# Start-up reorder: SSM parameter path ahead of the input normalisation, and C transposes ahead of the u products

A Trainium2 kernel in raw Bass, reviewed for correctness before it was run.

## The reference

~~~python
import math
import jax, jax.numpy as jnp
from jax import lax
import numpy as np
D_MODEL = 1024
BATCH = 1
SEQ = 512
DEPTH = 1
SSM_WIDTH = D_MODEL // 2
SSM_GROUP = 16
SSM_GROUPS = SSM_WIDTH // SSM_GROUP
SSM_STATE = 64
DT_MIN = 1e-3
DT_MAX = 1e-1
MLA_HEADS = 8
MLA_NOPE = 64
MLA_ROPE = 32
MLA_V = 64
MLA_Q_LORA = 384
MLA_KV_LORA = 256
ROPE_THETA = 10000.0
Q_BLOCK = 128
N_BRANCHES = 2
IN_SPLITS = [SSM_WIDTH,
             SSM_WIDTH + MLA_Q_LORA,
             SSM_WIDTH + MLA_Q_LORA + MLA_KV_LORA,
             SSM_WIDTH + MLA_Q_LORA + MLA_KV_LORA + MLA_ROPE]
IN_WIDTH = SSM_WIDTH + MLA_Q_LORA + MLA_KV_LORA + MLA_ROPE + N_BRANCHES * D_MODEL
MEM_TOKENS = 256
MEM_HEADS = 4
MEM_HEAD_DIM = D_MODEL // MEM_HEADS
PEER_HEADS = 8
PEER_N_KEYS = 128
PEER_EXPERTS = PEER_N_KEYS * PEER_N_KEYS
PEER_KEY_DIM = 256
PEER_HALF = PEER_KEY_DIM // 2
PEER_TOPK = 16
PEER_TOKEN_BLOCK = 128
NORM_EPS = 1e-6
kernel_name = "hybrid_s5_mla_peer_encoder"
def rms_norm(x, g):
    xf = x.astype(jnp.float32)
    y = xf * lax.rsqrt(jnp.mean(xf * xf, axis=-1, keepdims=True) + NORM_EPS)
    return (y * g.astype(jnp.float32)).astype(x.dtype)
def rope_tables(positions):
    inv_freq = 1.0 / (ROPE_THETA ** (jnp.arange(0, MLA_ROPE, 2, dtype=jnp.float32) / MLA_ROPE))
    ang = positions.astype(jnp.float32)[..., None] * inv_freq
    return jnp.cos(ang), jnp.sin(ang)
def apply_rope(t, cos, sin):
    t1, t2 = jnp.split(t, 2, axis=-1)
    cos = cos.astype(t.dtype)
    sin = sin.astype(t.dtype)
    return jnp.concatenate([t1 * cos - t2 * sin, t2 * cos + t1 * sin], axis=-1)
def _complex_linear_combine(left, right):
    ar1, ai1, br1, bi1 = left
    ar2, ai2, br2, bi2 = right
    ar = ar2 * ar1 - ai2 * ai1
    ai = ar2 * ai1 + ai2 * ar1
    br = ar2 * br1 - ai2 * bi1 + br2
    bi = ar2 * bi1 + ai2 * br1 + bi2
    return (ar, ai, br, bi)
def s5_direction(u, lam_re, lam_im, log_dt, b_re, b_im, c_re, c_im, reverse):
    f32 = jnp.float32
    lam_re = lam_re.astype(f32); lam_im = lam_im.astype(f32)
    dt = jnp.exp(log_dt.astype(f32))[:, None]
    mag = jnp.exp(lam_re * dt)
    ar = mag * jnp.cos(lam_im * dt)
    ai = mag * jnp.sin(lam_im * dt)
    nr = ar - 1.0
    den = lam_re * lam_re + lam_im * lam_im
    fr = (nr * lam_re + ai * lam_im) / den
    fi = (ai * lam_re - nr * lam_im) / den
    b_re = b_re.astype(f32); b_im = b_im.astype(f32)
    bb_re = fr[..., None] * b_re - fi[..., None] * b_im
    bb_im = fr[..., None] * b_im + fi[..., None] * b_re
    bu_re = jnp.einsum('blgc,gpc->blgp', u, bb_re)
    bu_im = jnp.einsum('blgc,gpc->blgp', u, bb_im)
    L = u.shape[1]
    a_re = jnp.broadcast_to(ar[None, None], (1, L) + ar.shape)
    a_im = jnp.broadcast_to(ai[None, None], (1, L) + ai.shape)
    _, _, s_re, s_im = lax.associative_scan(
        _complex_linear_combine, (a_re, a_im, bu_re, bu_im), reverse=reverse, axis=1)
    return (jnp.einsum('blgp,gcp->blgc', s_re, c_re.astype(f32))
            - jnp.einsum('blgp,gcp->blgc', s_im, c_im.astype(f32)))
def mla_attention(q_nope, q_rope, k_nope, k_rope, v):
    Bsz, L, H, _ = q_nope.shape
    nb = L // Q_BLOCK
    scale = (MLA_NOPE + MLA_ROPE) ** -0.5
    def to_blocks(t):
        return jnp.moveaxis(t.reshape((Bsz, nb, Q_BLOCK) + t.shape[2:]), 1, 0)
    def block(qs):
        qn, qr = qs
        s = (jnp.einsum('bqhd,bkhd->bhqk', qn, k_nope, preferred_element_type=jnp.float32)
             + jnp.einsum('bqhr,bkr->bhqk', qr, k_rope, preferred_element_type=jnp.float32)) * scale
        p = jax.nn.softmax(s, axis=-1).astype(v.dtype)
        return jnp.einsum('bhqk,bkhd->bqhd', p, v)
    o = lax.map(block, (to_blocks(q_nope), to_blocks(q_rope)))
    return jnp.moveaxis(o, 0, 1).reshape(Bsz, L, H * MLA_V)
def mixer_block(xn, cos, sin, w_in, b_gate, lam_re, lam_im, log_dt, b_re, b_im, c_re, c_im,
                d_skip, w_ssm_glu, g_q_lora, w_uq, g_kv_lora, w_ukv, w_mla_o, w_out):
    Bsz, L, _ = xn.shape
    proj = xn @ w_in
    u_ssm, c_q, c_kv, k_rope, gate_logits = jnp.split(proj, IN_SPLITS, axis=-1)
    u = u_ssm.reshape(Bsz, L, SSM_GROUPS, SSM_GROUP).astype(jnp.float32)
    y = (s5_direction(u, lam_re[0], lam_im[0], log_dt[0], b_re[0], b_im[0], c_re[0], c_im[0], False)
         + s5_direction(u, lam_re[1], lam_im[1], log_dt[1], b_re[1], b_im[1], c_re[1], c_im[1], True))
    y = y.reshape(Bsz, L, SSM_WIDTH) + d_skip.astype(jnp.float32) * u_ssm.astype(jnp.float32)
    y = jax.nn.gelu(y).astype(xn.dtype)
    glu_val, glu_gate = jnp.split(y @ w_ssm_glu, 2, axis=-1)
    branch_ssm = glu_val * jax.nn.sigmoid(glu_gate)
    c_q = rms_norm(c_q, g_q_lora)
    q = (c_q @ w_uq).reshape(Bsz, L, MLA_HEADS, MLA_NOPE + MLA_ROPE)
    q_nope = q[..., :MLA_NOPE]
    q_rope = apply_rope(q[..., MLA_NOPE:], cos[:, :, None], sin[:, :, None])
    c_kv = rms_norm(c_kv, g_kv_lora)
    kv = (c_kv @ w_ukv).reshape(Bsz, L, MLA_HEADS, MLA_NOPE + MLA_V)
    k_nope = kv[..., :MLA_NOPE]
    v = kv[..., MLA_NOPE:]
    k_rope = apply_rope(k_rope, cos, sin)
    branch_mla = mla_attention(q_nope, q_rope, k_nope, k_rope, v) @ w_mla_o
    gates = jax.nn.sigmoid((gate_logits + b_gate).astype(jnp.float32)).astype(xn.dtype)
    g_ssm, g_mla = jnp.split(gates, N_BRANCHES, axis=-1)
    return (g_ssm * branch_ssm + g_mla * branch_mla) @ w_out
def memory_cross_attention(hn, memn, w_q, w_kv, w_o):
    Bsz, L, _ = hn.shape
    M = memn.shape[1]
    q = (hn @ w_q).reshape(Bsz, L, MEM_HEADS, MEM_HEAD_DIM)
    k, v = jnp.split(memn @ w_kv, 2, axis=-1)
    k = k.reshape(Bsz, M, MEM_HEADS, MEM_HEAD_DIM)
    v = v.reshape(Bsz, M, MEM_HEADS, MEM_HEAD_DIM)
    s = jnp.einsum('blhd,bmhd->bhlm', q, k, preferred_element_type=jnp.float32) * (MEM_HEAD_DIM ** -0.5)
    p = jax.nn.softmax(s, axis=-1).astype(v.dtype)
    o = jnp.einsum('bhlm,bmhd->blhd', p, v).reshape(Bsz, L, D_MODEL)
    return o @ w_o
def peer_ffn(hn, w_q, sub_keys, u_emb, v_emb):
    Bsz, L, D = hn.shape
    tokens = hn.reshape(-1, PEER_TOKEN_BLOCK, D)
    def block(xc):
        T = xc.shape[0]
        q = (xc @ w_q).reshape(T, PEER_HEADS, 2, PEER_HALF)
        s = jnp.einsum('thsd,hsnd->thsn', q, sub_keys, preferred_element_type=jnp.float32)
        s1, i1 = lax.top_k(s[:, :, 0], PEER_TOPK)
        s2, i2 = lax.top_k(s[:, :, 1], PEER_TOPK)
        cand_s = (s1[..., :, None] + s2[..., None, :]).reshape(T, PEER_HEADS, PEER_TOPK * PEER_TOPK)
        cand_i = (i1[..., :, None] * PEER_N_KEYS + i2[..., None, :]).reshape(T, PEER_HEADS, PEER_TOPK * PEER_TOPK)
        top_s, pos = lax.top_k(cand_s, PEER_TOPK)
        idx = jnp.take_along_axis(cand_i, pos, axis=-1)
        gate = jax.nn.softmax(top_s, axis=-1)
        u = jnp.take(u_emb, idx, axis=0)
        act = jax.nn.gelu(jnp.einsum('thkd,td->thk', u, xc).astype(jnp.float32))
        vv = jnp.take(v_emb, idx, axis=0)
        return jnp.einsum('thk,thkd->td', (gate * act).astype(vv.dtype), vv)
    return lax.map(block, tokens).reshape(Bsz, L, D)
def setup_inputs(seed: int = 0) -> dict:
    key = jax.random.key(seed)
    ks = iter(jax.random.split(key, 48))
    def nrm(shape, std):
        return std * jax.random.normal(next(ks), shape, jnp.float32)
    def gain(shape):
        return 1.0 + nrm(shape, 0.02)
    G, P, Cg = SSM_GROUPS, SSM_STATE, SSM_GROUP
    x = nrm((BATCH, SEQ, D_MODEL), 1.0)
    mem = nrm((BATCH, MEM_TOKENS, D_MODEL), 1.0)
    positions = jnp.broadcast_to(jnp.arange(SEQ, dtype=jnp.int32)[None, :], (BATCH, SEQ))
    g_mix = gain((DEPTH, D_MODEL))
    w_in = nrm((DEPTH, D_MODEL, IN_WIDTH), D_MODEL ** -0.5)
    b_gate = nrm((DEPTH, N_BRANCHES * D_MODEL), 0.02)
    ssm_lam_re = -0.5 + nrm((DEPTH, 2, G, P), 0.01)
    ssm_lam_im = math.pi * jnp.arange(P, dtype=jnp.float32) + nrm((DEPTH, 2, G, P), 0.01)
    ssm_log_dt = jax.random.uniform(next(ks), (DEPTH, 2, G), jnp.float32,
                                    math.log(DT_MIN), math.log(DT_MAX))
    ssm_b_re = nrm((DEPTH, 2, G, P, Cg), (2 * Cg) ** -0.5)
    ssm_b_im = nrm((DEPTH, 2, G, P, Cg), (2 * Cg) ** -0.5)
    ssm_c_re = nrm((DEPTH, 2, G, Cg, P), P ** -0.5)
    ssm_c_im = nrm((DEPTH, 2, G, Cg, P), P ** -0.5)
    ssm_d = nrm((DEPTH, SSM_WIDTH), 1.0)
    w_ssm_glu = nrm((DEPTH, SSM_WIDTH, 2 * D_MODEL), SSM_WIDTH ** -0.5)
    g_q_lora = gain((DEPTH, MLA_Q_LORA))
    w_uq = nrm((DEPTH, MLA_Q_LORA, MLA_HEADS * (MLA_NOPE + MLA_ROPE)), MLA_Q_LORA ** -0.5)
    g_kv_lora = gain((DEPTH, MLA_KV_LORA))
    w_ukv = nrm((DEPTH, MLA_KV_LORA, MLA_HEADS * (MLA_NOPE + MLA_V)), MLA_KV_LORA ** -0.5)
    w_mla_o = nrm((DEPTH, MLA_HEADS * MLA_V, D_MODEL), (MLA_HEADS * MLA_V) ** -0.5)
    w_out = nrm((DEPTH, D_MODEL, D_MODEL), D_MODEL ** -0.5)
    g_mem_q = gain((DEPTH, D_MODEL))
    g_mem_kv = gain((DEPTH, D_MODEL))
    w_mem_q = nrm((DEPTH, D_MODEL, D_MODEL), D_MODEL ** -0.5)
    w_mem_kv = nrm((DEPTH, D_MODEL, 2 * D_MODEL), D_MODEL ** -0.5)
    w_mem_o = nrm((DEPTH, D_MODEL, D_MODEL), D_MODEL ** -0.5)
    g_peer = gain((DEPTH, D_MODEL))
    w_peer_q = nrm((DEPTH, D_MODEL, PEER_HEADS * PEER_KEY_DIM), D_MODEL ** -0.5)
    peer_sub_keys = nrm((DEPTH, PEER_HEADS, 2, PEER_N_KEYS, PEER_HALF), PEER_HALF ** -0.5)
    peer_u = nrm((DEPTH, PEER_EXPERTS, D_MODEL), D_MODEL ** -0.5)
    peer_v = nrm((DEPTH, PEER_EXPERTS, D_MODEL), PEER_HEADS ** -0.5)
    g_final = gain((D_MODEL,))
    return {"x": x, "mem": mem, "positions": positions, "g_mix": g_mix, "w_in": w_in,
            "b_gate": b_gate, "ssm_lam_re": ssm_lam_re, "ssm_lam_im": ssm_lam_im,
            "ssm_log_dt": ssm_log_dt, "ssm_b_re": ssm_b_re, "ssm_b_im": ssm_b_im,
            "ssm_c_re": ssm_c_re, "ssm_c_im": ssm_c_im, "ssm_d": ssm_d, "w_ssm_glu": w_ssm_glu,
            "g_q_lora": g_q_lora, "w_uq": w_uq, "g_kv_lora": g_kv_lora, "w_ukv": w_ukv,
            "w_mla_o": w_mla_o, "w_out": w_out, "g_mem_q": g_mem_q, "g_mem_kv": g_mem_kv,
            "w_mem_q": w_mem_q, "w_mem_kv": w_mem_kv, "w_mem_o": w_mem_o, "g_peer": g_peer,
            "w_peer_q": w_peer_q, "peer_sub_keys": peer_sub_keys, "peer_u": peer_u,
            "peer_v": peer_v, "g_final": g_final}
def reference(x, mem, positions, g_mix, w_in, b_gate, ssm_lam_re, ssm_lam_im, ssm_log_dt,
              ssm_b_re, ssm_b_im, ssm_c_re, ssm_c_im, ssm_d, w_ssm_glu, g_q_lora, w_uq,
              g_kv_lora, w_ukv, w_mla_o, w_out, g_mem_q, g_mem_kv, w_mem_q, w_mem_kv, w_mem_o,
              g_peer, w_peer_q, peer_sub_keys, peer_u, peer_v, g_final):
    cos, sin = rope_tables(positions)
    h = x
    for l in range(DEPTH):
        h = h + mixer_block(rms_norm(h, g_mix[l]), cos, sin, w_in[l], b_gate[l],
                            ssm_lam_re[l], ssm_lam_im[l], ssm_log_dt[l], ssm_b_re[l], ssm_b_im[l],
                            ssm_c_re[l], ssm_c_im[l], ssm_d[l], w_ssm_glu[l], g_q_lora[l], w_uq[l],
                            g_kv_lora[l], w_ukv[l], w_mla_o[l], w_out[l])
        h = h + memory_cross_attention(rms_norm(h, g_mem_q[l]), rms_norm(mem, g_mem_kv[l]),
                                       w_mem_q[l], w_mem_kv[l], w_mem_o[l])
        h = h + peer_ffn(rms_norm(h, g_peer[l]), w_peer_q[l], peer_sub_keys[l], peer_u[l], peer_v[l])
    return rms_norm(h, g_final)
_drawn_inputs = setup_inputs
def setup_inputs(seed=0):
    import zlib
    import numpy as np
    out = dict(_drawn_inputs(seed))
    spreads = {}
    factors = {'g_mix': 4.445,
     'b_gate': 8.0,
     'ssm_lam_re': 64.0,
     'g_q_lora': 8.0,
     'g_kv_lora': 7.101,
     'g_mem_q': 6.92,
     'g_mem_kv': 5.505,
     'g_final': 7.659,
     'g_peer': 8.0}
    for name, (base, spread) in spreads.items():
        noise = np.random.default_rng([zlib.crc32(name.encode()), seed]).standard_normal(out[name].shape)
        drawn = base * np.exp(spread * noise) if base else spread * noise
        out[name] = __import__('jax').numpy.asarray(drawn.astype(out[name].dtype))
    for name, factor in factors.items():
        out[name] = (out[name] * factor).astype(out[name].dtype)
    return out
~~~

## The kernel before

This version passed the check below.

Parts that the change does not touch are left out, as marked.

~~~python
import math
from contextlib import ExitStack
import numpy as np
import concourse.bass as bass
import concourse.mybir as mybir
F32 = mybir.dt.float32
F32R = mybir.dt.float32r
I32 = mybir.dt.int32
U32 = mybir.dt.uint32
ALU = mybir.AluOpType
ACT = mybir.ActivationFunctionType
AX = mybir.AxisListType
P = 128
T, D = 512, 1024
NT, KD = T // P, D // P
EPS = 1e-6
SW, G, CG = 512, 32, 16
CH = P // CG
M = T // CH
LAGS = 2 * CH - 1
GB = 8
NB = G // GB
NH, NOPE, ROPE, HV = 8, 64, 32, 64
QL, KVL = 384, 256
QD = NOPE + ROPE
MT, MH, MD = 256, 4, 256
PH, NK, KH, TOPK = 8, 128, 128, 16
NHS = 2 * PH
NG = NT * PH
VEC = {}
# ... lines 31 to 35 left out
NVEC = _at
C_ID, C_IOTA, C_ROPE = 0, P, P + 16
NCONST = C_ROPE + 4
NEG = -3.0e38
TWO_PI = 2 * math.pi
PI_HI = 6.28125
PI_MID = round((TWO_PI - PI_HI) * 2 ** 20) / 2 ** 20
PI_LO = TWO_PI - PI_HI - PI_MID
ROUND = 1.5 * 2 ** 23
PI_CLAMP = 3.1415925
SLOTS = 3
TOPK_STEPS = 25
SLAB = 2048
URING, VRING = 8, TOPK
DRING = 8
def host_constants():
    c = np.zeros((P, NCONST), np.float32)
    c[:, C_ID:C_ID + P] = np.eye(P, dtype=np.float32)
    c[:, C_IOTA:C_IOTA + 16] = np.arange(16, dtype=np.float32)
    freq = 1.0 / (np.float32(10000.0) ** (np.arange(0, ROPE, 2, dtype=np.float32) / np.float32(ROPE)))
    c[:, C_ROPE] = freq.astype(np.float32)[np.arange(P) % 16]
    cos_rows = slice(64, 96)
    c[cos_rows, C_ROPE + 1] = 0.25
    c[cos_rows, C_ROPE + 2] = math.pi / 2
    c[:, C_ROPE + 3] = 1.0
    c[96:112, C_ROPE + 3] = -1.0
    return c
LATENT_JOBS = [(("cq", 0), 0, 0), (("cq", 1), 0, 128), (("cq", 2), 1, 0),
               (("ckv", 0), 1, 128), (("ckv", 1), 2, 0), (("kr",), 2, 128)]
def psum_jobs():
    j = [("vec",), ("par",)]
    j += [("xT", k) for k in range(KD)]
    j += [("u", q) for q in range(4)] + [("C", 0), ("C", 1)]
    j += [("uT", q) for q in range(G // 4)]
    def latents(n):
        return [key for key, _, _ in LATENT_JOBS[2 * n:2 * n + 2]]
    def prep(b):
        return [("bT", b, r, s) for r in range(2) for s in range(2)] + [("D", b, s) for s in range(NB)]
    j += latents(0) + prep(0) + [("X", 0, 0), ("X", 0, 1)]
    for b in range(NB):
        if b + 1 < NB:
            j += latents(b + 1) + prep(b + 1) + [("X", b + 1, 0), ("X", b + 1, 1)]
        else:
            j += [("kvn",), ("qn",)]
        j += [("Y", b)]
    j += [("yt", q) for q in range(G // 4)] + [("yT", f) for f in range(4)]
    j += [("V", kt) for kt in range(NT)] + [("Q", 0), ("K", 0)]
    for i in range(NH * NT + 3):
        h, qt = divmod(i, NT)
        if i < NH * NT:
            j.append(("S", i))
# ... lines 87 to 135 left out
def encoder_layer(nc, x, mem, positions, g_mix, w_in, b_gate, ssm_lam_re, ssm_lam_im, ssm_log_dt,
# ... lines 137 to 140 left out
    with ctx:
        def sb(name, *shape, dt=F32):
            return ctx.enter_context(nc.sbuf_tensor(name, list(shape), dt))
        def sem(name):
            return ctx.enter_context(nc.semaphore(name))
# ... lines 146 to 152 left out
        H = sb("H", P, NT, D)
        def shared(name, n, alias):
            with nc.sbuf_tensor(name, [P, n], F32) as plain:
# ... lines 156 to 159 left out
        FT = FTm[:, :].rearrange("p (k t) -> p k t", k=KD)
# ... lines 161 to 173 left out
        U = reg(0, G, M)
        cqT, ckvT = reg(2048, 3, T), reg(3584, 2, T)
        VB = [reg(4608, GB, CH, CG), reg(5632, GB, CH, CG)]
        bb = [reg(6656, G, CG), reg(7168, G, CG)]
        Cc = [reg(7680, G, CG), reg(8192, G, CG)]
        EXT = [reg(8704, GB, LAGS, CG), reg(10624, GB, LAGS, CG)]
        Wtmp = reg(27456, NB, CH, CG)
        BT = [reg(12544, GB, P), reg(13568, GB, P)]
# ... lines 182 to 184 left out
        Z = [reg(18688, GB * M), reg(19200, GB * M)]
# ... lines 186 to 206 left out
        V = reg(7680, NT, NH * HV)
        OTs = [reg(9728, 4, T, base=Rr), reg(26368, 4, T, base=Rr)]
        posb = reg(11776, T).bitcast(I32)
        TAB = reg(12288, T)
        tA, tB, tC = reg(12800, T), reg(13312, T), reg(13824, T)
        QT = [reg(14336, T), reg(14848, T)]
        KT = [reg(at, T) for at in (15360, 15872, 24576, 25088)]
        Pm = [reg(16384, T), reg(16896, T)]
        PT = [reg(17408, NT, T), reg(19456, NT, T)]
# ... lines 216 to 230 left out
        SC = reg(1024, NT, 2, NK)
# ... lines 232 to 255 left out
        ps = [ctx.enter_context(nc.psum_tensor(f"bank{i}", [P, 512], F32)) for i in range(8)]
# ... lines 257 to 295 left out
        def await_full(eng, key):
            b, n = place[key]
            eng.wait_ge(filled[b], n + 1)
            return ps[b]
        def empty(key):
            return drained[place[key][0]]
        def await_drained(eng, key):
# ... lines 303 to 380 left out
        def await_place(eng, no):
            key, _, whole = units[no]
            if no == 0:
                return
            if key == ("out", 0):
                await_full(eng, ("gm", KD - 1))
            elif whole != units[no - 1][2] or key == ("out", 1):
                await_full(eng, units[no - 1 - (key == ("out", 1))][1][-1])
            elif no >= 2:
                await_full(eng, units[no - 2][1][-1])
        qw = slab(("pq", 0), 8, 256)
        Ub = [slabs[:, D * i:D * i + D] for i in range(2 * SLOTS)
              if i // 2 != slab_no[("pq", 0)] % SLOTS] + [WS[:, D * i:D * i + D] for i in range(4)]
        assert len(Ub) == URING
        block = ctx.enter_context(nc.Block())
        @block.sync
        def _(sp):
            sp.dma_start(cst[:, :], consts).then_inc(d_cst, 16)
            for t in range(NT):
                sp.dma_start(xn[:, t, :], x[0, P * t:P * t + P, :]).then_inc(d_x[t], 16)
            for name, w in (("g_mix", g_mix), ("g_mem_q", g_mem_q), ("g_mem_kv", g_mem_kv),
                            ("g_peer", g_peer), ("b_gate", b_gate), ("g_q_lora", g_q_lora),
                            ("g_kv_lora", g_kv_lora)):
                lo, n = VEC[name]
                sp.dma_start(vecrow[lo:lo + n, :], w[0].rearrange("(k p) -> k p", p=P)).then_inc(d_vec, 16)
            for i, w in enumerate((ssm_lam_re, ssm_lam_im)):
                sp.dma_start(parrow[i].rearrange("g (d p) -> g d p", d=2),
                             w[0].rearrange("d g p -> g d p")).then_inc(d_par, 16)
            sp.dma_start(dtrow, ssm_log_dt[0].rearrange("d g -> g d"), allow_slow_non_contiguous=True).then_inc(d_par, 16)
            sp.dma_start(drow[:, 0:CG], ssm_d[0].rearrange("(g c) -> g c", g=G)).then_inc(d_par, 16)
            def load_slab(n):
                key = plan[n][0]
                if n >= SLOTS:
                    last = plan[n - SLOTS][1]
                    if last[0] == "split":
                        sp.wait_ge(w_lo, unit_no[last[1:]] + 1)
                    else:
                        await_full(sp, last)
                for dst, src in slab_parts(key):
                    sp.dma_start(dst, src).then_inc(slab_in[n % SLOTS], 16)
            for n in range(SLOTS):
                load_slab(n)
            for n in range(SLOTS, 5):
                load_slab(n)
            for q in range(NB):
                await_drained(sp, ("D", q, NB - 1))
                if q:
                    await_full(sp, ("Y", q - 1))
                for s in range(CH):
                    sp.dma_start(DTm[CG * s:CG * s + CG, :, :],
                                 lags[:, :, CH - 1 - s:2 * CH - 1 - s, :].rearrange("p g l c -> p g (l c)")
                                 ).then_inc(d_within, 16)
                if q == 0:
                    load_slab(5)
            await_full(sp, ("Y", NB - 1))
            for k in range(3):
                src = w_uq[P * k:P * k + P, :].rearrange("p (h n) -> p h n", h=NH)
                sp.dma_start(wuq[:, k, :, 0:QD], src).then_inc(d_wuq, 16)
                sp.dma_start(wuq[:, k, :, QD:QD + 16], src[:, :, NOPE + 16:QD]).then_inc(d_wuq, 16)
                sp.dma_start(wuq[:, k, :, QD + 16:P], src[:, :, NOPE:NOPE + 16]).then_inc(d_wuq, 16)
            sp.dma_start(posb, positions[0].partition_broadcast(P)).then_inc(d_pos, 16)
            sp.dma_start(H[:, :, :], x[0].rearrange("(t p) d -> p t d", p=P)).then_inc(d_res, 16)
            for n in range(6, len(plan)):
                if plan[n][0] == ("mk", 0):
                    sp.wait_ge(mix_done, KD)
                    sp.dma_start(memx, mem[0].rearrange("(t p) d -> p t d", p=P)).then_inc(d_mem, 16)
                    sp.dma_start(keyraw, peer_sub_keys[0].rearrange("h s n d -> n (h s) d")).then_inc(d_key, 16)
                load_slab(n)
            await_full(sp, ("mo", 3, 1))
            sp.dma_start(gprow, g_peer[0].partition_broadcast(P)).then_inc(d_grow, 16)
            sp.dma_start(gfrow, g_final.partition_broadcast(P)).then_inc(d_grow, 16)
            for h in range(1, PH):
                sp.wait_ge(q_filled, h * 2)
                sp.dma_start(qw, rows(w_peer_q, h * 256, h * 256 + 256)).then_inc(qw_in, 16)
            for t in range(NT):
                sp.wait_ge(final_done, t + 1)
                sp.dma_start(out[0, P * t:P * t + P, :], xn[:, t, :]).then_inc(d_out, 16)
            sp.wait_ge(d_out, 16 * NT)
        NORMS = (NT, 2, NT, NT, NT)
        before = [sum(NORMS[:k]) for k in range(6)]
        PARTS = [(0, (0, 1, 2, 3)), (1, (0, 1)), (2, (0, 1)), (2, (2, 3)), (3, (0,)), (3, (1, 2, 3))]
# ... lines 462 to 464 left out
        def _(act):
            own = [0]
            def settle(ins):
                own[0] += 1
                ins.then_inc(c_act, 1)
                act.wait_ge(c_act, own[0])
            def copy_out(key, dst, src, scale=1.0):
                act.activation(dst, src, ACT.Copy, scale=scale).then_inc(empty(key), 1)
            def squares(part, src, scratch, kind=None):
                k, tiles = PARTS[part]
                for t in tiles:
                    if part == 0:
                        act.wait_ge(d_x[t], 16)
                    if kind:
                        for n in range(4):
                            await_drained(act, (kind, n, t // 2))
                    settle(act.activation(scratch, src[:, t, :], ACT.Square, accum_out=sumsq(k, t)))
                act.sem_inc(sq_done, 1)
                act.wait_ge(var_done, part + 1)
                lo, hi = 16 * k + tiles[0], 16 * k + tiles[-1] + 1
                act.activation(stat[:, 8 + lo:8 + hi], stat[:, 4 + lo:4 + hi], ACT.Sqrt).then_inc(std_done, 1)
            def high(key, dst, src, scale=1.0):
                act.activation(dst, src, ACT.Copy, scale=scale).then_inc(x_hi, 1)
            def split(no):
                if no >= len(units):
                    return
                src, (hi, lo) = unit(units[no][0])
                await_slab(act, unit_slab(units[no][0]))
                await_place(act, no)
                act.activation(hi, src, ACT.Copy).then_inc(w_hi, 1)
            def features(name, key, dst, width, parts=False):
                for k in range(KD):
                    b = await_full(act, (key, k))
                    c = VEC[name][0] + k
                    (high if parts else copy_out)((key, k), dst[:, k, :], b[:, 0:width], scale=vec[:, c:c + 1])
            squares(0, xn, FT[:, 0:2, :].rearrange("p k t -> p (k t)"))
            act.wait_ge(d_par, 64)
            settle(act.activation(dtrow, dtrow, ACT.Exp))
            for d in range(2):
                settle(act.activation(parrow[2][:, 64 * d:64 * d + 64],
                                      dtrow[:, d:d + 1].to_broadcast([G, 64]), ACT.Copy))
            act.activation(parrow[3].rearrange("g (j c) -> g j c", j=CH),
                           drow[:, 0:CG].unsqueeze(1).to_broadcast([G, CH, CG]), ACT.Copy).then_inc(par_rows, 1)
            await_drained(act, ("vec",))
            for k in range(0, KD, 2):
                b = await_full(act, ("xT", k))
                c = VEC["g_mix"][0] + k
                copy_out(("xT", k), FT[:, k, :], b[:, :], scale=vec[:, c:c + 1])
            act.wait_ge(args_done, 1)
            act.activation(sm[:, 6, :], sm[:, 4, :], ACT.Exp).then_inc(trig_done, 1)
            act.activation(sm[:, 12, :], sm[:, 4, :], ACT.Exp, scale=float(CH)).then_inc(trig_done, 1)
            act.activation(sm[:, 7:9, :], sm[:, 10:12, :], ACT.Sin).then_inc(trig_done, 1)
            for q in range(4):
                b = await_full(act, ("u", q))
                copy_out(("u", q), ustage[:, :, q, :], b[:, :].rearrange("p (g c) -> p g c", g=G))
            for r in range(2):
                b = await_full(act, ("C", r))
                copy_out(("C", r), Cc[r].rearrange("p g c -> p (g c)"), b[:, :])
            for q in range(G // 4):
                b = await_full(act, ("uT", q))
                src = b[0:64, :].rearrange("p (g m j) -> p g j m", g=4, j=2)
                settle(act.activation(U[0:64, 4 * q:4 * q + 4, :], src[:, :, 0, :], ACT.Copy))
                copy_out(("uT", q), U[64:128, 4 * q:4 * q + 4, :], src[:, :, 1, :])
            def latent(key):
                dst = krT if key == ("kr",) else (cqT if key[0] == "cq" else ckvT)[:, key[1], :]
                b = await_full(act, key)
                copy_out(key, dst, b[:, :])
            def windows(q):
                act.wait_ge(w_done, q + 1)
                act.wait_ge(zeros_set, 1)
                if q:
                    await_full(act, ("D", q - 1, NB - 1))
                for r, c in enumerate((Cc[0], negC)):
                    w = Wst[q][r]
                    act.activation(EXT[r][:, :, CH - 1, :], c[:, GB * q:GB * q + GB, :], ACT.Copy).then_inc(ext_done, 1)
                    act.activation(EXT[r][0:64, :, CH:, :].rearrange("p g j c -> p g (j c)"),
# ... lines 541 to 543 left out
            def block_prep(q):
                if q:
                    await_full(act, ("X", q - 1, 1))
                for r in range(2):
                    for s in range(2):
                        b = await_full(act, ("bT", q, r, s))
                        copy_out(("bT", q, r, s), BT[r][:, 4 * s:4 * s + 4, :].rearrange("p g n -> p (g n)"), b[:, :])
                if q:
                    act.wait_ge(d_within, 16 * CH * q)
# ... lines 553 to 580 left out
            gelu(NB - 1)
            act.wait_ge(s_done, 4 * NB)
            for q in range(G // 4):
                b = await_full(act, ("yt", q))
                for g in range(4):
                    ins = act.activation(ytok[:, :, 64 * q + 16 * g:64 * q + 16 * g + 16],
                                         b[0:M, P * g:P * g + P].rearrange("p (j c) -> p j c", j=CH), ACT.Copy)
                ins.then_inc(empty(("yt", q)), 1)
            for f in range(4):
                b = await_full(act, ("yT", f))
                high(("yT", f), yTs[0][:, f, :].rearrange("p (m j) -> p j m", j=CH),
                     b[:, :].rearrange("p (j m) -> p j m", j=CH))
            act.wait_ge(rope_arg, 1)
            act.activation(TAB, tA, ACT.Sin).then_inc(rope_sin, 1)
            for kt in range(NT):
                b = await_full(act, ("V", kt))
                copy_out(("V", kt), V[:, kt, :], b[:, :])
            def head_in(h):
# ... lines 599 to 602 left out
                if h % 2 == 0:
# ... lines 604 to 607 left out
                    copy_out(("K", h), KT[(h + 1) % 4][0:64, :], b[64:128, :])
            def exponentials(i, key, width, bufs, negs, scale, base, tkey):
                b = await_full(act, (key, i))
                act.wait_ge(negs, i + 1)
                if i >= 2:
                    await_full(act, (tkey, i - 2))
                act.activation(bufs[i % 2], b[:, 0:width], ACT.Exp, scale=scale,
                               bias=stat[:, base + i % 4:base + i % 4 + 1],
                               accum_out=stat[:, base + 4 + i % 4:base + 5 + i % 4]).then_inc(empty((key, i)), 1)
            head_in(0)
            for i in range(NH * NT + 3):
# ... lines 619 to 634 left out
                if i % 4 == 0 and 4 <= i <= 16:
                    for f in range(4):
                        await_full(act, ("yT", f))
                    k = 2 * (i // 4 - 1)
                    act.activation(FTs[0][:, k:k + 2, :], FT[:, k:k + 2, :], ACT.Copy).then_inc(f_hi, 1)
                if i == 20:
                    split(0)
                if i == 24:
                    split(1)
            for i in range(KD):
# ... lines 645 to 647 left out
                for n, kind in enumerate(("gs", "gm")):
                    b = await_full(act, (kind, i))
                    c = VEC["b_gate"][0] + KD * n + i
                    act.activation(s[1 + n], b[:, :], ACT.Sigmoid,
                                   bias=vec[:, c:c + 1]).then_inc(empty((kind, i)), 1)
                    split(4 * i + 2 + n)
                b = await_full(act, ("gate", i))
                act.activation(s[0], b[:, :], ACT.Sigmoid).then_inc(empty(("gate", i)), 1)
                split(4 * i + 4)
                split(4 * i + 5)
# ... lines 658 to 694 left out
            for half in range(2):
                b = await_full(act, ("p0", half))
                for n in range(4):
                    c = VEC["g_peer"][0] + 4 * half + n
                    ins = act.activation(FT[:, 4 * half + n, 0:P], b[:, P * n:P * n + P], ACT.Copy, scale=vec[:, c:c + 1])
                ins.then_inc(empty(("p0", half)), 1)
            for s in range(2):
                b = await_full(act, ("q0", s))
# ... lines 703 to 713 left out
            def gate_exponentials(g):
                act.wait_ge(gates_neg, g + 1)
                act.activation(ex, cv, ACT.Exp, bias=nmx, accum_out=esum).then_inc(gates_exp, 1)
            def gelu_of(g):
                act.wait_ge(dots, (g + 1) * TOPK)
                act.activation(gel, act_row, ACT.Gelu_apprx_tanh).then_inc(gelu_done, 1)
            def diagonals(g, t, first=False, slots=range(TOPK)):
                act.wait_ge(w_ready, g + 1)
                for s in slots:
                    if not first or s >= DRING:
                        act.wait_ge(v_summed, g * TOPK + (s - DRING + 1))
                    act.activation(diag[s % DRING], ident, ACT.Copy,
                                   scale=wgt[t % 2][:, s:s + 1]).then_inc(diag_done, 1)
            def head(h, first=False, last=False):
                for t in range(NT):
# ... lines 729 to 757 left out
        def _(dve):
# ... lines 759 to 768 left out
            highs = [0]
            def low(key, dst, src, hi, scale=None):
                highs[0] += 1
                dve.wait_ge(x_hi, highs[0])
                if scale is None:
                    ins = dve.tensor_tensor(dst, src, hi, ALU.subtract)
                else:
                    ins = dve.scalar_tensor_tensor(dst, src, scale, hi, ALU.mult, ALU.subtract)
                ins.then_inc(empty(key), 1)
            def low_features(name, key, parts, width):
                for k in range(KD):
# ... lines 780 to 782 left out
            def split(no):
# ... lines 784 to 789 left out
                dve.tensor_tensor(lo, src, hi, ALU.subtract).then_inc(w_lo, 1)
            def normalise(part, src, dst):
                k, tiles = PARTS[part]
                lo, hi = 16 * k + tiles[0], 16 * k + tiles[-1] + 1
                dve.wait_ge(sq_done, part + 1)
                dve.tensor_scalar(stat[:, 4 + lo:4 + hi], stat[:, lo:hi], 1.0 / D, EPS,
                                  ALU.mult, ALU.add).then_inc(var_done, 1)
                dve.wait_ge(std_done, part + 1)
                step(dve.reciprocal(stat[:, 12 + lo:12 + hi], stat[:, 8 + lo:8 + hi]))
                for t in tiles:
                    c = stat[:, 16 * k + 12 + t:16 * k + 13 + t]
                    dve.tensor_scalar(dst[:, t, :], src[:, t, :], c, None, ALU.mult).then_inc(xn_done, 1)
            def reduce_turns(src, dst, n, turn=0.0, angle=0.0):
                step(dve.tensor_scalar(n, src, 1.0 / TWO_PI, turn, ALU.mult, ALU.add))
                step(dve.tensor_scalar(n, n, ROUND, -ROUND, ALU.add, ALU.add))
                step(dve.scalar_tensor_tensor(dst, n, -PI_HI, src, ALU.mult, ALU.add))
                step(dve.scalar_tensor_tensor(dst, n, -PI_MID, dst, ALU.mult, ALU.add))
                step(dve.scalar_tensor_tensor(dst, n, -PI_LO, dst, ALU.mult, ALU.add))
                step(dve.tensor_scalar(dst, dst, angle, PI_CLAMP, ALU.add, ALU.min))
                step(dve.tensor_scalar(dst, dst, -PI_CLAMP, None, ALU.max))
            for t in range(NT):
                dve.wait_ge(d_x[t], 16)
            normalise(0, xn, xn)
            b = await_full(dve, ("vec",))
            dve.tensor_copy(vec[:, :], b[:, 0:NVEC]).then_inc(empty(("vec",)), 1)
            b = await_full(dve, ("par",))
            dve.tensor_copy(sm[:, 0:4, :].rearrange("p a g -> p (a g)"), b[:, 0:4 * G]).then_inc(empty(("par",)), 1)
            await_drained(dve, ("par",))
            lre, lim, dt, dsk = (sm[:, i, :] for i in range(4))
            tt(sm[:, 4, :], lre, dt, ALU.mult)
            tt(sm[:, 5, :], lim, dt, ALU.mult)
            reduce_turns(sm[:, 5, :], sm[:, 10, :], sm[:, 9, :], 0.25, math.pi / 2)
            reduce_turns(sm[:, 5, :], sm[:, 11, :], sm[:, 9, :])
            dve.sem_inc(args_done, 1)
            for k in range(1, KD, 2):
                b = await_full(dve, ("xT", k))
                c = VEC["g_mix"][0] + k
                dve.tensor_scalar(FT[:, k, :], b[:, :], vec[:, c:c + 1], None, ALU.mult).then_inc(empty(("xT", k)), 1)
            dve.wait_ge(trig_done, 3)
            mag, co, si = sm[:, 6, :], sm[:, 7, :], sm[:, 8, :]
            def pw(r, k):
                return sm[:, 16 + 9 * r + k, :]
            step(dve.memset(pw(0, 0), 1.0))
            step(dve.memset(pw(1, 0), 0.0))
            tt(pw(0, 1), mag, co, ALU.mult)
            tt(pw(1, 1), mag, si, ALU.mult)
            def cmul(o, a, b, tmp):
                tt(tmp[0], a[0], b[0], ALU.mult)
                tt(tmp[1], a[1], b[1], ALU.mult)
                tt(o[0], tmp[0], tmp[1], ALU.subtract)
                tt(tmp[0], a[0], b[1], ALU.mult)
                tt(tmp[1], a[1], b[0], ALU.mult)
                tt(o[1], tmp[0], tmp[1], ALU.add)
# ... lines 843 to 870 left out
            tt(sm[:, 85, :], sm[:, 85, :], sm[:, 81, :], ALU.mult)
            dve.wait_ge(d_ssm, 16 * 8)
            fr, fi = (sm[:, 84 + r, :].unsqueeze(2).to_broadcast([P, G, CG]) for r in range(2))
            tg = [t.rearrange("p (g c) -> p g c", g=G) for t in t4]
# ... lines 875 to 896 left out
            def outputs(q):
# ... lines 898 to 901 left out
                dve.tensor_tensor(U[:, gs, :], b[:, :].rearrange("p (g m) -> p g m", g=GB), skip,
                                  ALU.add).then_inc(empty(("Y", q)), 1)
                await_drained(dve, ("Y", q))
            def scaled_latents(k):
# ... lines 906 to 914 left out
            for q in range(NB):
# ... lines 916 to 948 left out
                if q == NB - 1:
                    for k, (key, n) in enumerate(((("kvn",), KVL), (("qn",), QL))):
                        b = await_full(dve, key)
                        dve.tensor_scalar(lat[k], b[:, :], 1.0 / n, EPS, ALU.mult, ALU.add).then_inc(empty(key), 1)
                        await_drained(dve, key)
                        dve.sem_inc(lat_var, 1)
# ... lines 955 to 974 left out
            step(dve.tensor_scalar(TAB, TAB, cst[:, C_ROPE + 3:C_ROPE + 4], None, ALU.mult))
            def turn(src, dsts):
                step(dve.tensor_tensor(tA[64:96, :], src[64:96, :], TAB[64:96, :], ALU.mult))
                step(dve.tensor_tensor(tB[64:96, :], src[96:128, :], TAB[96:128, :], ALU.mult))
# ... lines 979 to 982 left out
            def head_in(h):
                await_drained(dve, ("Q", h))
                signal(turn(QT[h % 2], [QT[h % 2]])[0], qk_done, h + 1)
            def row_max(i, key, width, negs, scale, base):
                b = await_full(dve, (key, i))
                c = stat[:, base + i % 4:base + i % 4 + 1]
                step(dve.tensor_reduce(c, b[:, 0:width], AX.X, ALU.max))
                dve.tensor_scalar(c, c, -scale, None, ALU.mult).then_inc(negs, 1)
            def normal(i, key, bufs, done, base):
                await_drained(dve, (key, i))
# ... lines 993 to 996 left out
            for i in range(NH * NT + 3):
# ... lines 998 to 1001 left out
                if 2 <= i < NH * NT + 2:
                    h, qt = divmod(i - 2, NT)
                    if qt % 2 == 0:
# ... lines 1005 to 1007 left out
                        dve.tensor_copy(PT[h % 2][:, :, P * qt:P * qt + P],
                                        b[:, :].rearrange("p (k q) -> p k q", k=NT)).then_inc(empty(("PT", i - 2)), 1)
                if i % NT == 2 and i // NT + 1 < NH:
                    head_in(i // NT + 1)
# ... lines 1012 to 1025 left out
            for i in range(KD):
# ... lines 1027 to 1030 left out
                await_drained(dve, ("gate", i))
                dve.tensor_tensor(s[3], b[:, :], s[0], ALU.mult).then_inc(empty(("val", i)), 1)
                split(4 * i + 4)
                await_drained(dve, ("val", i))
# ... lines 1035 to 1037 left out
                await_drained(dve, ("gm", i))
                dve.tensor_tensor(s[4], b[:, :], s[2], ALU.mult).then_inc(empty(("mla", i)), 1)
                await_drained(dve, ("mla", i))
                tt(s[4], s[3], s[4], ALU.add)
# ... lines 1042 to 1044 left out
            def residual(kind, part):
                for n in range(4):
                    for p in range(2):
                        b = await_full(dve, (kind, n, p))
                        h = H[:, 2 * p:2 * p + 2, 256 * n:256 * n + 256]
                        dve.tensor_tensor(h, b[:, :].rearrange("p (t n) -> p t n", t=2), h,
                                          ALU.add).then_inc(empty((kind, n, p)), 1)
                    if kind == "out":
                        split(unit_no[("out", 0)] + n + 2)
# ... lines 1054 to 1067 left out
            for n in range(4):
                b = await_full(dve, ("Km", n))
                dve.tensor_copy(KmT[:, 2 * n:2 * n + 2, :].rearrange("p m t -> p (m t)"), b[:, :]).then_inc(empty(("Km", n)), 1)
                split(unit_no[("mk", 0)] + n + 2)
            for n in range(4):
                b = await_full(dve, ("Vm", n))
                dve.tensor_copy(Vm[:, :, 256 * n:256 * n + 256],
                                b[:, :].rearrange("p (t n) -> p t n", t=2)).then_inc(empty(("Vm", n)), 1)
                split(unit_no[("mv", 0)] + n + 2)
            low_features("g_mem_q", "hT", hTs, T)
            for m in range(2, KD):
                split(unit_no[("mq", m)])
            for i in range(MH * NT + 3):
# ... lines 1081 to 1084 left out
                if 2 <= i < MH * NT + 2:
# ... lines 1086 to 1089 left out
                    dve.tensor_copy(PTm[h % 2][:, :, P * qt:P * qt + P],
                                    b[:, 0:MT].rearrange("p (k q) -> p k q", k=2)).then_inc(empty(("PTm", i - 2)), 1)
                if i >= 3 and (i - 3) % NT == NT - 1:
                    h = (i - 3) // NT
# ... lines 1094 to 1174 left out
            def final_rows(t):
                dve.wait_ge(std_done, len(PARTS) + t + 1)
                c = stat[:, 76 + t:77 + t]
                step(dve.reciprocal(c, stat[:, 72 + t:73 + t]))
                dve.scalar_tensor_tensor(xn[:, t, :], H[:, t, :], c, gfrow, ALU.mult, ALU.mult).then_inc(final_done, 1)
            b = await_full(dve, ("s0",))
            lstep(dve.tensor_copy(SC[:, 0, :, :], b[:, 0:2 * NK].rearrange("p (s n) -> p s n", s=2)))
# ... lines 1182 to 1205 left out
        def _(pe):
            def turn(key, pieces):
                b = take(pe, key)
                for dst, src in pieces(b):
                    n = src.shape[0]
                    last = pe.transpose(dst, src, ident[0:n, 0:n])
                last.then_inc(full(key), 1)
            def product(key, groups, ready=None):
                b = take(pe, key)
                for m, (dst, terms) in enumerate(groups(b)):
                    for n, (lhs, rhs) in enumerate(terms):
                        if ready and m == 0 and n * KD % len(terms) == 0:
                            ready(n * KD // len(terms))
                        last = pe.matmul(dst, lhs, rhs, start=(n == 0), stop=(n == len(terms) - 1))
                last.then_inc(full(key), 1)
            def columns(t):
                return slice(P * t, P * t + P)
            def three(lhs, rhs):
                def terms(ks, by_tile=False):
                    pairs = ((0, 0), (1, 0), (0, 1))
                    order = [(k, q) for k in range(ks) for q in pairs] if by_tile else [(k, q) for q in pairs for k in range(ks)]
                    return [(lhs(a, k), rhs(b, k)) for k, (a, b) in order]
                return terms
            pe.wait_ge(d_cst, 16)
            pe.wait_ge(d_vec, 16 * 7)
            turn(("vec",), lambda b: [(b[:, 0:NVEC], vecrow[:, :])])
            pe.wait_ge(par_rows, 1)
            turn(("par",), lambda b: [(b[:, G * i:G * i + G], parrow[i]) for i in range(4)])
            for k in range(KD):
                pe.wait_ge(xn_done, before[1])
                turn(("xT", k), lambda b: [(b[:, columns(t)], xn[:, t, columns(k)]) for t in range(NT)])
            await_slab(pe, ("u", 0))
            await_slab(pe, ("u", 1))
            by_step = [FT[:, k, :].rearrange("p (n q) -> p q n", q=4) for k in range(KD)]
            for q in range(4):
                product(("u", q), lambda b: [
                    (b[:, 256 * n:256 * n + 256],
                     [(by_step[k][:, q, :], slab(("u", n), 8, 256)[:, k, :]) for k in range(KD)])
                    for n in range(2)], None if q else lambda k: await_drained(pe, ("xT", k)))
            pe.wait_ge(d_ssm, 16 * 8)
            for r in range(2):
                turn(("C", r), lambda b: [(b[:, columns(q)], Craw[r][:, q, :]) for q in range(NB)])
            for q in range(4):
                await_drained(pe, ("u", q))
            for q in range(G // 4):
                turn(("uT", q), lambda b: [
                    (b[0:64, columns(g)], ustage[:, 4 * q + g, :, :].rearrange("p q c -> p (q c)")) for g in range(4)])
            def latent(key, s, at):
                await_slab(pe, ("c", s))
                w = slab(("c", s), 8, 256)
                product(key, lambda b: [(b[:, :], [(w[:, k, at:at + 128], FT[:, k, :]) for k in range(KD)])])
            def block_prep(q):
                pe.wait_ge(vb_done, 2 * (q + 1))
                for r in range(2):
                    for s in range(2):
                        turn(("bT", q, r, s), lambda b: [
                            (b[:, columns(g)], VB[r][:, 4 * s + g, :, :].rearrange("p j c -> p (j c)"))
                            for g in range(4)])
                pe.wait_ge(ext_done, 6 * (q + 1))
                for s in range(NB):
                    product(("D", q, s), lambda b: [
                        (b[0:CG, LAGS * CG * g:LAGS * CG * (g + 1)],
                         [(bb[r][:, GB * q + 2 * s + g, :],
                           EXT[r][:, 2 * s + g, :, :].rearrange("p l c -> p (l c)")) for r in range(2)])
# ... lines 1270 to 1283 left out
            for q in range(NB):
# ... lines 1285 to 1298 left out
                product(("Y", q), lambda b: [
                    (b[:, M * g:M * g + M], [(DTm[:, g, :], U[:, GB * q + g, :]), (wre[:, g, :], Sst[0][:, g, :]),
                                             (wim[:, g, :], Sst[1][:, g, :])]) for g in range(GB)])
            pe.wait_ge(yg_done, NB)
            for q in range(G // 4):
                turn(("yt", q), lambda b: [(b[0:M, columns(g)], U[:, 4 * q + g, :]) for g in range(4)])
# ... lines 1305 to 1452 left out
            def scores(h, s, first=False):
# ... lines 1454 to 1459 left out
                ins.then_inc(s_filled, 1)
            def group(g, t, taken=True):
                if taken:
                    pe.wait_ge(acc_taken, g - 1)
# ... lines 1464 to 1487 left out
        def _(pool):
# ... lines 1489 to 1496 left out
            for r, w in enumerate((ssm_c_re, ssm_c_im)):
                for d in range(2):
                    pool.dma_start(Craw[r][:, :, 64 * d:64 * d + 64],
                                 w[0, d].rearrange("(b g) c p -> (g c) b p", b=NB)).then_inc(d_ssm, 16)
            for r, w in enumerate((ssm_b_re, ssm_b_im)):
                for d in range(2):
                    pool.dma_start(bb[r][64 * d:64 * d + 64, :, :],
                                 w[0, d].rearrange("g p c -> p g c")).then_inc(d_ssm, 16)
            step(pool.memset(mask, 1.0))
            step(pool.memset(mask[0:64, 0:1], 0.0))
# ... lines 1507 to 1510 left out
            pool.sem_inc(zeros_set, 1)
            pool.wait_ge(trig_done, 3)
            one, two = (sm[:, 14, :], sm[:, 15, :]), (sm[:, 66, :], sm[:, 72, :])
            step(pool.tensor_copy(one[0], sm[:, 7, :]))
# ... lines 1515 to 1527 left out
            for n in range(5):
                square(levels[n + 1], levels[n])
            await_full(pool, ("xT", KD - 1))
            step(pool.memset(Tre[:, :, 0:1], 1.0))
            step(pool.memset(Tim[:, :, 0:1], 0.0))
# ... lines 1533 to 1609 left out
NAMES = ["x", "mem", "positions", "g_mix", "w_in", "b_gate", "ssm_lam_re", "ssm_lam_im", "ssm_log_dt",
# ... lines 1611 to 1613 left out
WEIGHTS = {"w_in", "w_ssm_glu", "w_uq", "w_ukv", "w_mla_o", "w_out", "w_mem_q", "w_mem_kv", "w_mem_o",
           "w_peer_q", "peer_u", "peer_v"}
def kernel(**inputs):
# ... lines 1617 to 1623 left out
    args = [nc.dram_tensor(f"in_{n}", a.shape, mybir.dt.from_np(a.dtype), kind="ExternalInput").ap()
            for n, a in arrays.items()]
    out = nc.dram_tensor("out_0", (1, T, D), F32, kind="ExternalOutput").ap()
# ... lines 1627 to 1630 left out
~~~

## The change

The change starts the S5 parameter chain (dt, lambda, the trigonometric arguments) as early as possible. The parameter DMAs, the `par` transpose and the argument reduction move ahead of the squares, the first normalisation and the `vec` transpose. ScalarE issues its Exp and Sin work before it evacuates the transposed features. The two C transposes move ahead of the u products, so the C coefficients are on hand sooner, and `psum_jobs` is reordered to match.

~~~diff
--- before.py
+++ after.py
@@ -62,11 +62,11 @@
     return c
 LATENT_JOBS = [(("cq", 0), 0, 0), (("cq", 1), 0, 128), (("cq", 2), 1, 0),
                (("ckv", 0), 1, 128), (("ckv", 1), 2, 0), (("kr",), 2, 128)]
 def psum_jobs():
-    j = [("vec",), ("par",)]
-    j += [("xT", k) for k in range(KD)]
-    j += [("u", q) for q in range(4)] + [("C", 0), ("C", 1)]
+    j = [("par",), ("vec",)]
+    j += [("xT", k) for k in range(KD)] + [("C", 0), ("C", 1)]
+    j += [("u", q) for q in range(4)]
     j += [("uT", q) for q in range(G // 4)]
     def latents(n):
         return [key for key, _, _ in LATENT_JOBS[2 * n:2 * n + 2]]
     def prep(b):
@@ -395,20 +395,20 @@
         block = ctx.enter_context(nc.Block())
         @block.sync
         def _(sp):
             sp.dma_start(cst[:, :], consts).then_inc(d_cst, 16)
+            for i, w in enumerate((ssm_lam_re, ssm_lam_im)):
+                sp.dma_start(parrow[i].rearrange("g (d p) -> g d p", d=2),
+                             w[0].rearrange("d g p -> g d p")).then_inc(d_par, 16)
+            sp.dma_start(dtrow, ssm_log_dt[0].rearrange("d g -> g d"), allow_slow_non_contiguous=True).then_inc(d_par, 16)
+            sp.dma_start(drow[:, 0:CG], ssm_d[0].rearrange("(g c) -> g c", g=G)).then_inc(d_par, 16)
             for t in range(NT):
                 sp.dma_start(xn[:, t, :], x[0, P * t:P * t + P, :]).then_inc(d_x[t], 16)
             for name, w in (("g_mix", g_mix), ("g_mem_q", g_mem_q), ("g_mem_kv", g_mem_kv),
                             ("g_peer", g_peer), ("b_gate", b_gate), ("g_q_lora", g_q_lora),
                             ("g_kv_lora", g_kv_lora)):
                 lo, n = VEC[name]
                 sp.dma_start(vecrow[lo:lo + n, :], w[0].rearrange("(k p) -> k p", p=P)).then_inc(d_vec, 16)
-            for i, w in enumerate((ssm_lam_re, ssm_lam_im)):
-                sp.dma_start(parrow[i].rearrange("g (d p) -> g d p", d=2),
-                             w[0].rearrange("d g p -> g d p")).then_inc(d_par, 16)
-            sp.dma_start(dtrow, ssm_log_dt[0].rearrange("d g -> g d"), allow_slow_non_contiguous=True).then_inc(d_par, 16)
-            sp.dma_start(drow[:, 0:CG], ssm_d[0].rearrange("(g c) -> g c", g=G)).then_inc(d_par, 16)
             def load_slab(n):
                 key = plan[n][0]
                 if n >= SLOTS:
                     last = plan[n - SLOTS][1]
@@ -496,31 +496,31 @@
                 for k in range(KD):
                     b = await_full(act, (key, k))
                     c = VEC[name][0] + k
                     (high if parts else copy_out)((key, k), dst[:, k, :], b[:, 0:width], scale=vec[:, c:c + 1])
-            squares(0, xn, FT[:, 0:2, :].rearrange("p k t -> p (k t)"))
             act.wait_ge(d_par, 64)
             settle(act.activation(dtrow, dtrow, ACT.Exp))
             for d in range(2):
                 settle(act.activation(parrow[2][:, 64 * d:64 * d + 64],
                                       dtrow[:, d:d + 1].to_broadcast([G, 64]), ACT.Copy))
             act.activation(parrow[3].rearrange("g (j c) -> g j c", j=CH),
                            drow[:, 0:CG].unsqueeze(1).to_broadcast([G, CH, CG]), ACT.Copy).then_inc(par_rows, 1)
+            squares(0, xn, FT[:, 0:2, :].rearrange("p k t -> p (k t)"))
+            act.wait_ge(args_done, 1)
+            act.activation(sm[:, 6, :], sm[:, 4, :], ACT.Exp).then_inc(trig_done, 1)
+            act.activation(sm[:, 12, :], sm[:, 4, :], ACT.Exp, scale=float(CH)).then_inc(trig_done, 1)
+            act.activation(sm[:, 7:9, :], sm[:, 10:12, :], ACT.Sin).then_inc(trig_done, 1)
             await_drained(act, ("vec",))
             for k in range(0, KD, 2):
                 b = await_full(act, ("xT", k))
                 c = VEC["g_mix"][0] + k
                 copy_out(("xT", k), FT[:, k, :], b[:, :], scale=vec[:, c:c + 1])
-            act.wait_ge(args_done, 1)
-            act.activation(sm[:, 6, :], sm[:, 4, :], ACT.Exp).then_inc(trig_done, 1)
-            act.activation(sm[:, 12, :], sm[:, 4, :], ACT.Exp, scale=float(CH)).then_inc(trig_done, 1)
-            act.activation(sm[:, 7:9, :], sm[:, 10:12, :], ACT.Sin).then_inc(trig_done, 1)
+            for r in range(2):
+                b = await_full(act, ("C", r))
+                copy_out(("C", r), Cc[r].rearrange("p g c -> p (g c)"), b[:, :])
             for q in range(4):
                 b = await_full(act, ("u", q))
                 copy_out(("u", q), ustage[:, :, q, :], b[:, :].rearrange("p (g c) -> p g c", g=G))
-            for r in range(2):
-                b = await_full(act, ("C", r))
-                copy_out(("C", r), Cc[r].rearrange("p g c -> p (g c)"), b[:, :])
             for q in range(G // 4):
                 b = await_full(act, ("uT", q))
                 src = b[0:64, :].rearrange("p (g m j) -> p g j m", g=4, j=2)
                 settle(act.activation(U[0:64, 4 * q:4 * q + 4, :], src[:, :, 0, :], ACT.Copy))
@@ -806,13 +806,8 @@
                 step(dve.scalar_tensor_tensor(dst, n, -PI_MID, dst, ALU.mult, ALU.add))
                 step(dve.scalar_tensor_tensor(dst, n, -PI_LO, dst, ALU.mult, ALU.add))
                 step(dve.tensor_scalar(dst, dst, angle, PI_CLAMP, ALU.add, ALU.min))
                 step(dve.tensor_scalar(dst, dst, -PI_CLAMP, None, ALU.max))
-            for t in range(NT):
-                dve.wait_ge(d_x[t], 16)
-            normalise(0, xn, xn)
-            b = await_full(dve, ("vec",))
-            dve.tensor_copy(vec[:, :], b[:, 0:NVEC]).then_inc(empty(("vec",)), 1)
             b = await_full(dve, ("par",))
             dve.tensor_copy(sm[:, 0:4, :].rearrange("p a g -> p (a g)"), b[:, 0:4 * G]).then_inc(empty(("par",)), 1)
             await_drained(dve, ("par",))
             lre, lim, dt, dsk = (sm[:, i, :] for i in range(4))
@@ -820,8 +815,13 @@
             tt(sm[:, 5, :], lim, dt, ALU.mult)
             reduce_turns(sm[:, 5, :], sm[:, 10, :], sm[:, 9, :], 0.25, math.pi / 2)
             reduce_turns(sm[:, 5, :], sm[:, 11, :], sm[:, 9, :])
             dve.sem_inc(args_done, 1)
+            for t in range(NT):
+                dve.wait_ge(d_x[t], 16)
+            normalise(0, xn, xn)
+            b = await_full(dve, ("vec",))
+            dve.tensor_copy(vec[:, :], b[:, 0:NVEC]).then_inc(empty(("vec",)), 1)
             for k in range(1, KD, 2):
                 b = await_full(dve, ("xT", k))
                 c = VEC["g_mix"][0] + k
                 dve.tensor_scalar(FT[:, k, :], b[:, :], vec[:, c:c + 1], None, ALU.mult).then_inc(empty(("xT", k)), 1)
@@ -1226,26 +1226,26 @@
                     order = [(k, q) for k in range(ks) for q in pairs] if by_tile else [(k, q) for q in pairs for k in range(ks)]
                     return [(lhs(a, k), rhs(b, k)) for k, (a, b) in order]
                 return terms
             pe.wait_ge(d_cst, 16)
+            pe.wait_ge(par_rows, 1)
+            turn(("par",), lambda b: [(b[:, G * i:G * i + G], parrow[i]) for i in range(4)])
             pe.wait_ge(d_vec, 16 * 7)
             turn(("vec",), lambda b: [(b[:, 0:NVEC], vecrow[:, :])])
-            pe.wait_ge(par_rows, 1)
-            turn(("par",), lambda b: [(b[:, G * i:G * i + G], parrow[i]) for i in range(4)])
             for k in range(KD):
                 pe.wait_ge(xn_done, before[1])
                 turn(("xT", k), lambda b: [(b[:, columns(t)], xn[:, t, columns(k)]) for t in range(NT)])
+            pe.wait_ge(d_ssm, 16 * 8)
+            for r in range(2):
+                turn(("C", r), lambda b: [(b[:, columns(q)], Craw[r][:, q, :]) for q in range(NB)])
             await_slab(pe, ("u", 0))
             await_slab(pe, ("u", 1))
             by_step = [FT[:, k, :].rearrange("p (n q) -> p q n", q=4) for k in range(KD)]
             for q in range(4):
                 product(("u", q), lambda b: [
                     (b[:, 256 * n:256 * n + 256],
                      [(by_step[k][:, q, :], slab(("u", n), 8, 256)[:, k, :]) for k in range(KD)])
                     for n in range(2)], None if q else lambda k: await_drained(pe, ("xT", k)))
-            pe.wait_ge(d_ssm, 16 * 8)
-            for r in range(2):
-                turn(("C", r), lambda b: [(b[:, columns(q)], Craw[r][:, q, :]) for q in range(NB)])
             for q in range(4):
                 await_drained(pe, ("u", q))
             for q in range(G // 4):
                 turn(("uT", q), lambda b: [
~~~

## The check

The check is the build for the chip, then a run in the instruction-level simulator with its race detector on. The run must end, and the outputs must be finite and agree with the reference within bounds. The ways it can end:

A. it passes
B. a data race: two accesses to the same memory (SBUF, PSUM or DRAM) that nothing orders, a PSUM bank conflict among them
C. a semaphore race: a wait that different increments can meet, or an increment or clear that is not ordered with a wait and can change what the wait sees
D. deadlock or hang: instructions wait on each other for ever, whether the build finds the cycle, the simulator stops, or the run times out
E. NaN or inf turns up in an output or on the way
F. wrong values: finite, but they differ from the reference by more than the check allows
G. a read of memory that was never written or still holds another tile's data, or an access out of bounds
H. the build refuses the kernel: no space, an operand or instruction that the hardware rules do not allow, or a check of the builder such as low-precision accumulation
I. the chip stops the program with an error

## The review, before the run

**PSUM order.** `psum_jobs` now lists par, vec, xT0–7, C0–1, u0–3, uT. The PE issues exactly that order. Ten jobs still precede the C and u groups, and those groups still total six, so later positions do not move. The placement helper is not shown. If it rotates over eight banks, par is 0, vec 1, xT0–5 are 2–7, xT6 is 0, xT7 is 1, C is 2–3, u is 4–7 and uT starts at 0.

**Deadlock.**
- ACT signals `par_rows` after `d_par` reaches 64, which is four DMAs of 16. PE then turns par, and DVE copies it and raises `args_done`.
- DVE next enters `normalise(0)` and waits for `sq_done`. ACT has by then entered `squares(0)`, which needs only `d_x`.
- ACT waits for `var_done`, which DVE gives, and DVE waits for `std_done`, which ACT gives. ACT then finds `args_done` already set.
- PE waits for `d_vec` at 112 and `xn_done` at 4. C0 and C1 need xT0 and xT1 drained, one by ACT and one by DVE, and neither of those drains waits on C.
- ACT drains C and then u, in the order PE fills them. No cycle found.

**Semaphore counts.** `trig_done` still reaches 3, `d_ssm` 128 and `par_rows` 1. Each bank's drains are serialised by the next `take`.

**Buffers.**
- The scratch in `FT[:, 0:2]` is settled before `sq_done`, and its rewrite follows xT, so it is safe.
- `Cc` is written after C is full. PE runs in order, so its reads of `xn` are finished by then.
- `sm[:, 6:9]` and `sm[:, 12]` are written after `args_done`, which follows stepped DVE work.
- Pool now starts its powers earlier, but its `Tre`/`Tim` writes still follow `await_full(pool, ("xT", KD - 1))`.

**Least trusted place: `vec` on the Vector engine.** DVE writes it with `dve.tensor_copy(vec[:, :], b[:, 0:NVEC]).then_inc(empty(("vec",)), 1)`. The next DVE compute instruction is the k = 1 feature copy. It reads `vec[:, c:c + 1]` as a per-partition scalar.

Before the change, the par copy and `await_drained(dve, ("par",))` stood between the two. That waited on a later DVE instruction's completion and so covered the vec copy. Dozens of stepped operations followed as well. After the change, that wait comes before the vec copy and protects nothing behind it.

The only wait left between the write and the read is `await_full(dve, ("xT", 1))`. The chain behind it is PE's xT1, then `xn_done` at 4, which comes from the last normalise instruction, issued before the vec copy. With eight banks, xT1 lands in a bank nobody has used, so `take` does not wait for vec either. Only xT7 would reuse vec's bank, and DVE reaches that after k = 1, 3 and 5. ACT protects itself with `await_drained(act, ("vec",))`; DVE has no such line.

The rest of the DVE code waits for its own result before reading it: `step(dve.reciprocal(...))` before its scalar use, and `await_drained(dve, ("val", i))`. The Trainium skill's "VectorE: DVE Perf Modes" page says that the pipeline DRAIN does not make a same-engine read-after-write safe, and that a [P,1] scalar operand is read stale without a semaphore. In simulated time the copy probably lands before xT1 fills, so the values may be right. A detector working on ordering would still report the unordered write and read.

**Numerics and shapes.** No formula or access pattern changed, so values should match if the order holds.

Chances: A 15, B 74, C 3, D 3, E 1, F 2, G 1, H 1, I 0.

Forecast: B

## The result

The version failed with a data race.

~~~text
RaceCondition: Single-core race (core 0)
READ(vec) without proper synchronization with prior op WRITE(vec) which is DVE instruction #24, but this READ is only synchronized with DVE instructions through #23.
Prior Instruction I-2520 : DVE TensorCopy wait:S[filled1]>=1 out=[dt.float32@vec_set:[[53, 128], [1, 53]]] in=[dt.float32@bank1_set:[[512, 128], [1, 53]]]  update:S[drained1]++1
Current Instruction I-2522 : DVE TensorScalarPtr wait:S[filled3]>=1 out=[dt.float32@FT_set+512:[[4096, 128], [1, 512]]] in=[dt.float32@bank3_set:[[512, 128], [1, 512]], dt.float32@vec_set+1:[[53, 128], [1, 1]]] op0=AluOpType.mult reverse0=False op1=AluOpType.bypass reverse1=False apply_transpose=False is_tensor_scalar_addr=False is_scalar_tensor_tensor=False is_tensor_tensor_scan=False negate_second_output=False  update:S[drained3]++1
~~~

## The repair

A later version passed the same check. Against the failing version:

~~~diff
--- before.py
+++ after.py
@@ -815,18 +815,19 @@
             tt(sm[:, 5, :], lim, dt, ALU.mult)
             reduce_turns(sm[:, 5, :], sm[:, 10, :], sm[:, 9, :], 0.25, math.pi / 2)
             reduce_turns(sm[:, 5, :], sm[:, 11, :], sm[:, 9, :])
             dve.sem_inc(args_done, 1)
             for t in range(NT):
                 dve.wait_ge(d_x[t], 16)
             normalise(0, xn, xn)
             b = await_full(dve, ("vec",))
             dve.tensor_copy(vec[:, :], b[:, 0:NVEC]).then_inc(empty(("vec",)), 1)
+            await_drained(dve, ("vec",))
             for k in range(1, KD, 2):
                 b = await_full(dve, ("xT", k))
                 c = VEC["g_mix"][0] + k
                 dve.tensor_scalar(FT[:, k, :], b[:, :], vec[:, c:c + 1], None, ALU.mult).then_inc(empty(("xT", k)), 1)
             dve.wait_ge(trig_done, 3)
             mag, co, si = sm[:, 6, :], sm[:, 7, :], sm[:, 8, :]
             def pw(r, k):
                 return sm[:, 16 + 9 * r + k, :]
             step(dve.memset(pw(0, 0), 1.0))
~~~

## Why

The fault lies between two Vector instructions that now follow each other directly. The write is `dve.tensor_copy(vec[:, :], b[:, 0:NVEC]).then_inc(empty(("vec",)), 1)`. The read is the first trip, k = 1, of the odd-feature loop, which takes `vec[:, c:c + 1]` as its per-partition scalar.

The message identifies both. I-2520 reads bank1 and writes `vec`, so bank 1 is vec's bank. I-2522 waits on `filled3`, writes `FT_set+512` and reads `vec_set+1`. With 512 columns per feature block, that is k = 1.

The number in the message can be counted from the code, taking each `tt` as one instruction:
- The par copy is #1 and the two `tt` products are #2 and #3.
- Two calls of `reduce_turns`, seven instructions each, reach #17.
- In `normalise(0, xn, xn)` the variance is #18, the reciprocal is #19 and the four scalings are #20 to #23.
- The vec copy is #24.

The only wait the read has is `await_full(dve, ("xT", k))`. PE signals that after `pe.wait_ge(xn_done, before[1])`, and `before[1]` is 4. The fourth `xn_done` comes from instruction #23. So the read knows of Vector work through #23 and no further, which is what the tool says. Nothing PE does before filling xT1 waits for bank 1 to be drained, because xT1 goes into bank 3.

Before the change the order was safe without a line of its own. The vec copy came first, then the par copy, then `await_drained(dve, ("par",))`. That waited for a later Vector instruction, so it also covered the vec copy. The stepped argument arithmetic followed it, before any feature copy. Moving the parameter block ahead took this wait to a place before the vec copy, where it covers nothing behind it. ScalarE kept its own wait, `await_drained(act, ("vec",))`, so its even features are not the ones reported.

The repair adds one line after the copy: `await_drained(dve, ("vec",))`. Vector now waits for the increment that the copy itself makes on completion, on `drained1`. The read at k = 1 follows that wait, and so do k = 3, 5 and 7. This is a cure: it puts a real completion wait between producer and consumer, the same form the file uses in `await_drained(dve, ("val", i))`. The diff has no other line, and the version with it passed.

It follows that the rest of the reorder was not at fault. The moved DMAs, the early Exp and Sin work, the early par turn and the C transposes ahead of the u products all stay in the passing version.

The evidence does not say whether any value was ever read stale in the simulator. The detector stopped on the missing order, and no output comparison from the failing version is shown.

## On a chip

Possibly: the Trainium skill's page "VectorE: DVE Perf Modes" reports that a [P,1] scalar operand written by the preceding Vector instruction was read stale on trn2 when no semaphore stood between them, which here would scale a feature block by whatever `vec` held before the copy. In this code the read also waits for PE to fill xT1, which may give the copy time to land, so neither the code nor the page settles whether harm would occur.

## The review in hindsight

The review named the fault and the letter. The deciding step was to ask what the Vector engine itself had waited for since writing `vec`: "After the change, that wait comes before the vec copy and protects nothing behind it."

It then followed the one remaining wait back to its source, "the last normalise instruction, issued before the vec copy". The tool confirms this as "only synchronized with DVE instructions through #23".

Its assumed bank rotation, offered as a guess because the helper is not shown, agrees with the message: vec in bank 1 and xT1 in bank 3. Comparing ScalarE's `await_drained(act, ("vec",))` with the missing Vector line also pointed at the repair that was made. One count is loose: the "Dozens of stepped operations" before the first feature copy were sixteen, two `tt` products and fourteen in `reduce_turns`. The argument does not depend on it.

## What to carry to other kernels

When a block of code is moved, list the waits inside it and ask which earlier writes they were covering, because a wait for one Vector result can, as here, also cover older Vector work. A wait for one DMA need not give such cover for older DMAs. An engine that reads its own recent output needs a wait or an explicit drain that covers that output's completion; program order alone is not enough. If the only wait between goes through another engine, trace it back to the exact instruction that released that engine and check that it is a compute instruction or a drain at or after the write, or stands behind a wait or an explicit drain that covers the write.
